# A change to a kernel

A Trainium2 kernel in raw Bass. Each change is traced through the code before it is run; then its result is given, and at the end why.

## The inputs

From the reference program:

~~~python
D_MODEL = 1024
BATCH = 1
SEQ = 256
DEPTH = 2
N_A_LAYERS = (DEPTH + 1) // 2
N_B_LAYERS = DEPTH // 2
DIFF_HEAD_DIM = 64
DIFF_V_DIM = 2 * DIFF_HEAD_DIM
DIFF_HEADS = D_MODEL // DIFF_V_DIM
MOBA_HEAD_DIM = 64
MOBA_HEADS = D_MODEL // MOBA_HEAD_DIM
MOBA_BLOCK = 256
MOBA_TOPK = 3
D_FF = 4 * D_MODEL
REL_BUCKETS = 32
REL_MAX_DIST = 128
REL_HEADS = 2 * DIFF_HEADS
Q_BLOCK = 128
DEEPNORM_ALPHA = (2 * DEPTH) ** 0.25
DEEPNORM_BETA = (8 * DEPTH) ** -0.25
LN_EPS = 1e-5
DEPTH_2 = 1
RET_HEADS = 4
RET_DK = 256
RET_DV = 256
RET_CHUNK = 128
MLA_HEADS = 8
MLA_NOPE = 128
MLA_ROPE = 64
MLA_V = 128
MLA_Q_LORA = 384
MLA_KV_LORA = 256
ATTN_BLOCK = 128
ROPE_THETA = 10000.0
N_GROUPS = 4
EXPERTS_PER_GROUP = 8
TOP_K = 2
D_EXPERT = 256
EPS = 1e-6
RET_QK_W = RET_HEADS * RET_DK
RET_V_W = RET_HEADS * RET_DV
MLA_V_W = MLA_HEADS * MLA_V
SPLITS = [RET_QK_W, RET_QK_W, RET_V_W, RET_V_W, MLA_Q_LORA, MLA_KV_LORA, MLA_ROPE, D_MODEL, D_MODEL]
IN_W = sum(SPLITS)
def setup_inputs(seed=0):
    out = dict(first_inputs(seed))
    for name, value in second_inputs(seed + 1).items():
        if name != "x":
            out[name + "_2"] = value
    return out
def setup_inputs(seed=0):
    import zlib
    import numpy as np
    out = dict(_drawn_inputs(seed))
    spreads = {}
    factors = {'lam_a': 8.0,
     'subln_a': 7.066,
     'b_ada_2': 2.784,
     'norm1_2': 6.261,
     'norm2_2': 4.839,
     'q_norm_2': 8.0,
     'kv_norm_2': 8.0,
     'b_grp_2': 6.046,
     'b_exp_2': 5.93,
     'final_norm_2': 2.834}
    for name, (base, spread) in spreads.items():
        noise = np.random.default_rng([zlib.crc32(name.encode()), seed]).standard_normal(out[name].shape)
        drawn = base * np.exp(spread * noise) if base else spread * noise
        out[name] = __import__('jax').numpy.asarray(drawn.astype(out[name].dtype))
    for name, factor in factors.items():
        out[name] = (out[name] * factor).astype(out[name].dtype)
    return out
~~~

## The kernel

This version passes the check below. Parts that the changes do not touch are left out, as marked.

~~~python
import math
from contextlib import ExitStack
import numpy as np
import concourse.bass as bass
from concourse import mybir
D = 1024
KT = D // 128
SEQ = 256
QT = SEQ // 128
D_FF = 4096
PAIRS = D_FF // 256
RING = 4
# ... lines 13 to 80 left out
def program(nc, A):
# ... lines 82 to 84 left out
    with ctx:
        def sb(name, shape, dt=f32):
            return ctx.enter_context(nc.sbuf_tensor(name, shape, dt))
# ... lines 88 to 98 left out
        h_tm = sb("h_tm", [128, QT, D])
        with nc.sbuf_tensor("u_rows", [128, QT, D], f32) as u_rows:
            u_tm = u_rows
        x_hi = sb("x_hi", [128, KT, SEQ], f32r)
        x_lo = sb("x_lo", [128, KT, SEQ], f32r)
        hid_hi = sb("hid_hi", [128, 2, 2, SEQ], f32r)
        hid_lo = sb("hid_lo", [128, 2, 2, SEQ], f32r)
        q_t = sb("q_t", [128, KT, SEQ])
        o_tm = sb("o_tm", [128, QT, D])
        big = sb("big", [128, 6144])
        scr = sb("scr", [128, 2, 1536])
        mod = sb("mod", [128, 6144])
# ... lines 111 to 118 left out
        modc = sb("modc", [128, 2, 8])
# ... lines 120 to 125 left out
        brow = sb("brow", [1, 64])
# ... lines 127 to 130 left out
        rstd = sb("rstd", [128, 8])
# ... lines 132 to 136 left out
        def con(name, rows=128):
            if name in LATE_AT:
                a, b = LATE_AT[name]
                if name == "mask":
                    return late_mask
                return stage[:, :, :].rearrange("p a b -> p (a b)")[:, a:b]
            a, b = CONST_AT[name]
            return consts[0:rows, a:b]
        ident = con("ident")
# ... lines 146 to 159 left out
        merged = q_t[:, :, :].rearrange("p (q a) t -> p q (a t)", q=2)
        lat = o_tm[:, :, 0:896]
        lat_t = scr[:, 1, 0:1280].rearrange("p (c t) -> p c t", c=5)
        st_ret = scr[:, 0, :].rearrange("p (h k) -> p h k", h=4)
        o_mla = mod[:, 0:2048].rearrange("p (q n) -> p q n", q=2)
        xe = k_t
        room = [0, 0]
        def carve(part, *dims):
            size = math.prod(dims)
            at = room[part]
            room[part] += size
            assert room[part] <= 1536
            names = "abc"[:len(dims)]
            piece = scr[:, part, at:at + size]
            if len(dims) == 1:
                return piece
            pattern = f"p ({' '.join(names)}) -> p {' '.join(names)}"
            return piece.rearrange(pattern, **dict(zip(names[:-1], dims[:-1])))
        sel, gsel = (carve(0, QT, 128) for _ in range(2))
        hid_e = carve(0, 256)
        silu_e = carve(0, 256)
        turned = carve(0, 512)
        y_hi, y_lo = (x_lo[:, 4 * i:4 * i + 4, :].rearrange("p (a b) t -> p a (b t)", a=2) for i in range(2))
        place_t = hid_hi[:, 0, 0, :]
        w3_slots = [stage[:, :, :].rearrange("p a b -> p (a b)"), mod[:, 0:2048], big[:, 0:2048], big[:, 2048:4096]]
        w2_slots = [big[:, 4096:6144], v_tm[:, :, :].rearrange("p a b -> p (a b)"), mod[:, 2048:4096],
                    o_tm[:, :, :].rearrange("p a b -> p (a b)")]
        upto = carve(1, QUADS, QUADS)
        steps_of = carve(1, QUADS, ROUNDS)
        limits, most, counts = (carve(1, 8) for _ in range(3))
        tabs_f = carve(1, 8 + 72)
        base_f = carve(1, 72)
        shift_f = carve(1, 72)
        passed = q_t[:, 0:3, :].rearrange("p a b -> p (a b)")[:, 0:576].rearrange("p (i s) -> p i s", s=QUADS)
        lg_groups = carve(1, QT, 4)
# ... lines 195 to 200 stand in the diff
        now = sb("now", [128, 8])
        gate_now = sb("gate_now", [128, 8])
        slot_gate = sb("slot_gate", [128, 1])
        warm = sb("warm", [128, 1])
        squares = scr[:, 0, 0:1024]
        y_f = [k_t[:, 4 * half:4 * half + 4, 128:256] for half in range(2)]
        x_pair = x_hi, x_lo
        def tiles_of_halves():
            return [(slice(4 * half, 4 * half + 4), slice(q * 128, (q + 1) * 128)) for half in range(2)
# ... lines 210 to 215 left out
        def head_banks(c):
            return pp[:, :, :] if c >= 6 else acc[:, 2 * (c % 2):2 * (c % 2) + 2, :]
        def head_bank(c, m):
            return head_banks(c)[:, m, :]
        acc = ctx.enter_context(nc.psum_tensor("acc", [128, 4, 512], f32))
        pp = ctx.enter_context(nc.psum_tensor("pp", [128, 2, 512], f32))
        tp = ctx.enter_context(nc.psum_tensor("tp", [128, 2, 512], f32))
        ret_bank = [acc[:, i, :] for i in (0, 2, 1, 3)]
        up_bank, turn_bank, y_bank = pp[:, 0, :], pp[:, 1, :], (tp[:, 0, :], tp[:, 1, :])
        def sem(name):
            return ctx.enter_context(nc.semaphore(name))
        w_full = [sem(f"w_full{i}") for i in range(RING)]
        w1_here = [sem(f"w1_here{e}") for e in range(4)]
        ada_full = [sem(f"ada_full{i}") for i in range(2)]
        S = {n: sem(n) for n in """
            w_used half_used hi_ready lo_ready xf_ready x_split xh_ready part_ready tile_ready sq_done late_in mask_in consts_in x_in relb_in vec_in lam_in onehot_in rowsg_in rowsb_in small_in badd_in
            relb_set vecrow_set bias_mm bias_copied bias_dram bias_in vec_mm vec_done
            tp_ready tp_done tp_split x_ready v_done q_done k_done sc_ready nmax_ready exp_done attw_ready o_ready o_done
            oms_done osq_ready osq_rstd o_scaled ln_stat ln_rstd ln_out h_done up_ready relu_done hid_ready hid_used
            dve_chain act_chain pool_chain lam_ready lam_exp lam_done c_silu ada_step ada_done mod_mm mod_done modc_done
# ... lines 236 to 242 stand in the diff
        block = ctx.enter_context(nc.Block())
        def w_row_tiles(w, kt, cols):
            return w[kt * 128:(kt + 2) * 128, cols].rearrange("(k p) n -> p k n", p=128)
        def w_cols(w, cols):
            return w[:, cols].rearrange("(k p) n -> p k n", p=128)
        def raw_half(b, k):
            s = ring[:, slot_of(b), :]
            if B_C <= b < B_RQK:
# ... lines 251 to 271 left out
        def _(sp):
            def load(b, src, at=0):
                n = src.shape[1] * src.shape[2]
                if b >= RING:
                    old = b - RING
                    if is_split(old):
                        sp.wait_ge(S["lo_ready"], half_index(old, 1) + 1)
                    else:
                        sp.wait_ge(S["w_used"], whole_index(old) + 1)
                dst = ring[:, slot_of(b), 0:n].rearrange("p (k n) -> p k n", k=src.shape[1])
                sp.dma_start(dst, src).then_inc(w_full[slot_of(b)], 16)
            def cols(a, n):
                return slice(a, a + n)
            sp.dma_start(consts[:, :], A["consts"]).then_inc(S["consts_in"], 16)
            sp.dma_start(h_tm[:, :, :], A["x"][0, :, :].rearrange("(q p) n -> p q n", p=128)).then_inc(S["x_in"], 16)
            for layer in range(2):
# ... lines 288 to 307 left out
                for j in range(PAIRS):
# ... lines 309 to 311 left out
                    if layer == 1 and j == 4:
                        for x in range(2):
                            sp.dma_start(ukv[x], A["w_ukv_2"][0, 128 * x:128 * x + 128, :]).then_inc(S["ukv_in"], 16)
# ... lines 315 to 321 left out
            for i in range(3):
                w = A["w_uq_2"][0, i * 128:(i + 1) * 128, :].rearrange("p (h c) -> p h c", c=192)
                load(B_UQ + i, w[:, :, 0:128])
                for x in range(2):
                    sp.dma_start(ring[:, slot_of(B_UQ + i), 1024 + 256 * x:1280 + 256 * x]
# ... lines 327 to 333 left out
            def load_part(dst, src, done):
                sp.dma_start(dst.rearrange("p (k n) -> p k n", k=src.shape[1]), src).then_inc(done, 16)
# ... lines 336 to 341 left out
            for b, w, c in ((B_RV, w_in, 2048), (B_RG, w_in, 3072), (B_GR, w_in, 4800), (B_GM, w_in, 5824),
                            (B_RO, A["w_ret_o_2"][0, :, :], 0), (B_MO, A["w_mla_o_2"][0, :, :], 0)):
                for i in range(4):
                    half, k = divmod(i, 2)
                    load(b + i, w[512 * k:512 * k + 512, cols(c + 512 * half, 512)].rearrange("(k p) n -> p k n", p=128))
                    if b + i == B_GR + 1:
                        sp.wait_ge(S["st_ready"], 4)
                        load_w3(0, 0)
                    elif b + i == B_RO + 2:
                        sp.wait_ge(S["yret_ready"], QT)
                        load_w3(0, 2)
                    elif b + i == B_MO + 1:
                        sp.wait_ge(S["xh_ready"], 20)
                        load_w3(0, 1)
            for i in range(4):
                load(B_WO + i, w_row_tiles(A["w_out_2"][0, :, :], 2 * i, cols(0, D)))
                if i == 1:
                    sp.wait_ge(S["ret_merged"], 2 * QT)
                    load_w3(0, 3)
            sp.wait_ge(S["mla_merged"], 2 * QT)
            load_w2(0, 0)
            for i in range(4):
                sp.wait_ge(S["lo_ready"], half_index(B_WO + i, 1) + 1)
                load_w1(0, slot_of(B_WO + i))
            sp.wait_ge(S["half_used"], half_index(B_WO + 3, 1) + 1)
            load_w2(0, 1)
# ... lines 368 to 373 stand in the diff
            for s in range(1, QUADS):
                done = sp.value_load(tabs[0:1, s - 1:s], min_val=1, max_val=CHUNKS)
                sp.wait_ge(S["w3_used"], done)
                for e in range(4):
                    load_w3(s, e)
                sp.wait_ge(S["w2_used"], done)
                for e in range(4):
                    load_w2(s, e)
                if s + 1 < QUADS:
                    sp.wait_ge(S["w1_moved"], 4 * s + 1)
                    for e in range(4):
                        load_w1(s + 1, e)
            for i in range(2 * QT):
                q, half = divmod(i, 2)
                cols = slice(512 * half, 512 * half + 512)
                sp.wait_ge(S["out_ready"], i + 1)
                sp.dma_start(A["out"][0, q * 128:(q + 1) * 128, cols], h_tm[:, q, cols]).then_inc(S["out_stored"], 16)
            sp.wait_ge(S["out_stored"], 32 * QT)
        @block.gpsimd
        def _(pool):
            n = [0]
            def link(ins):
                n[0] += 1
                ins.then_inc(S["pool_chain"], 1)
                pool.wait_ge(S["pool_chain"], n[0])
# ... lines 399 to 411 left out
            pool.dma_start(brow[0:1, 0:4], A["b_grp_2"]).then_inc(S["small_in"], 16)
            pool.dma_start(brow[0:1, 4:36], A["b_exp_2"]).then_inc(S["small_in"], 16)
            link(pool.memset(mod[:, :], 0.0))
            pool.dma_start(mod[0:1, :], A["b_ada_2"]).then_inc(S["badd_in"], 16)
# ... lines 416 to 445 left out
            pool.wait_ge(S["r_out"], 1)
# ... lines 447 to 452 left out
            pool.dma_start(w_rt[:, :, 0:4], A["w_grp_2"][0, :, :].rearrange("(k p) n -> p k n", p=128))\
                .then_inc(S["small_in"], 16)
            pool.dma_start(w_rt[:, :, 4:36], A["w_exp_2"][0, :, :].rearrange("(k p) n -> p k n", p=128))\
# ... lines 456 to 464 left out
            pool.wait_ge(S["trips_ready"], 1)
# ... lines 466 to 474 left out
        def _(pe):
# ... lines 476 to 499 left out
            def busy(count, bank=pp[:, 1, :]):
                for _ in range(count):
                    pe.matmul(bank[:, 0:CONST_COLS], ident, consts[:, :], start=True, stop=True)
# ... lines 503 to 524 left out
            def tokens_out(b, freed=None, by_tile=False, before=lambda i, j: None, cuts=(0, 512, 1024)):
                def part(i, j, q):
                    k, half = divmod(j, 2)
                    kt = 2 * i + k
# ... lines 529 to 543 left out
                if by_tile:
# ... lines 545 to 549 left out
                    last.then_inc(S["tile_ready"], 1)
# ... lines 551 to 554 left out
            def tile_first_out(b, turn, filler, cuts=(0, 512, 1024)):
                def part(i, j, q):
                    k, half = divmod(j, 2)
                    kt = 2 * i + k
# ... lines 559 to 587 left out
            def halves_out(b, x, freed=None, before=lambda i, k: None):
                for i in range(4):
# ... lines 590 to 592 left out
                    for k in range(2):
                        before(i, k)
                        half_ready(b + i, k)
                        for e in range(2):
                            kt = 4 * (i % 2) + 2 * k + e
# ... lines 598 to 603 left out
            def features_out(b, bank, before=lambda j: None):
                for j in range(4):
# ... lines 606 to 609 left out
                    for i in range(4):
                        kt = 4 * k + i
# ... lines 612 to 629 left out
            turned_at = {}
# ... lines 631 to 653 left out
            def attention(layer):
                b = B_ATT[layer]
                def vectors(i, j):
                    if layer == 0 and (i, j) == (3, 0):
                        pe.wait_ge(S["vec_in"], 16 * len(VEC))
                        pe.transpose(pp[:, 1, 0:128], vec_rows[:, :], ident).then_inc(S["vec_mm"], 1)
# ... lines 660 to 802 left out
            pe.matmul(pp[0:16, 0, :], relb[:, :], onehot, start=True, stop=True).then_inc(S["bias_mm"], 1)
# ... lines 804 to 826 left out
            pe.wait_ge(S["r_row0"], 1)
            tile_to_feature_major(o_tm, 0)
            def turn_second():
                pe.wait_ge(S["r_out"], 1)
# ... lines 831 to 932 left out
            for h in range(4):
                bank = ret_bank[h]
                pe.wait_ge(S["rv_done"], 2 * (h // 2 + 1))
                for c in range(2):
                    pe.matmul(bank[:, 0:256], k_t[:, 2 * h + c, 0:128], q_t[:, 2 * h + c, :],
                              start=(c == 0), stop=(c == 1))
                for c in range(2):
                    last = pe.matmul(bank[:, 256:384], k_t[:, 2 * h + c, 128:256], q_t[:, 2 * h + c, 128:256],
# ... lines 941 to 953 left out
            def turn_y(i, k):
                if (i, k) in ((1, 1), (2, 1)):
                    pe.wait_ge(S["yret_ready"], i)
                turn_tile(o_tm, i, k)
# ... lines 958 to 974 left out
            def out_part(i, k, half, q):
                kt, tok = 2 * i + k, slice(q * 128, (q + 1) * 128)
                return product(acc[:, 2 * q + half, :], (late_pair[0][:, kt, tok], late_pair[1][:, kt, tok]),
                               w_parts(B_WO + i, k, slice(512 * half, 512 * half + 512)),
                               start=(kt == 0), stop=(kt == 7))
# ... lines 980 to 998 left out
            last.then_inc(S["tile_ready"], 1)
            for half in range(2):
                for i in range(2, 4):
                    for k in range(2):
                        last = out_part(i, k, half, 1)
                        if half == 1:
                            last.then_inc(S["half_used"], 1)
                if half == 0:
                    last.then_inc(S["tile_ready"], 1)
# ... lines 1008 to 1031 stand in the diff
            pe.matmul(pp[:, 0, 32:64], con("tri"), picked[:, 1, :], start=False, stop=True)
            pe.matmul(pp[:, 0, 64:96], con("ones"), picked[:, 0, :], start=True, stop=False)
            pe.matmul(pp[:, 0, 64:96], con("ones"), picked[:, 1, :], start=False, stop=True).then_inc(S["pos_ready"], 1)
            def gather(half):
                for j in range(4):
                    f = slice(512 * half + 128 * j, 512 * half + 128 * j + 128)
                    for q in range(QT):
# ... lines 1039 to 1044 stand in the diff
            gather(1)
            residual_in(1)
            pe.wait_ge(S["trips_ready"], 1)
            chunks = pe.value_load(tabs[0:1, 7:8], min_val=QUADS, max_val=CHUNKS)
            def combine(half, stop=False, tiles=range(QT)):
                for q in tiles:
                    for y in (y_hi, y_lo):
                        last = pe.matmul(acc[:, 2 * q + half, :], place_t[:, 128 * q:128 * q + 128], y[:, half, :],
                                         start=False, stop=stop and y is y_lo)
                return last
            def up(part, weight):
                for kt in range(KT):
                    for e in range(4):
                        last = pe.matmul(up_bank[32 * e:32 * e + 32, 256 * part:256 * part + 256],
                                         xe[:, kt, 32 * e:32 * e + 32], weight(e, slice(256 * kt, 256 * kt + 256)),
                                         start=(kt == 0), stop=(kt == KT - 1))
# ... lines 1061 to 1100 left out
        def _(act):
            groups = [0]
            def copied(dsts, scales=None, shifts=None):
# ... lines 1104 to 1107 left out
                for i, dst in enumerate(dsts):
                    n = dst.shape[1] if len(dst.shape) == 2 else dst.shape[1] * dst.shape[2]
                    src = tp[:, g % 2, off:off + n]
                    if len(dst.shape) == 3:
                        src = src.rearrange("p (a b) -> p a b", a=dst.shape[1])
                    if scales is None:
                        last = act.activation(dst, src, ACT.Copy)
                    elif shifts is None:
                        last = act.activation(dst, src, ACT.Identity, scale=scales[i])
                    else:
                        last = act.activation(dst, src, ACT.Identity, scale=scales[i], bias=shifts[i])
                    off += n
                last.then_inc(S["tp_done"], 1)
            def to_feature_major(dst, scale=None, shift=None, fast=True):
                for q in range(QT):
                    for half in range(2):
                        fs = range(4 * half, 4 * half + 4)
                        if scale is None:
                            copied([dst[:, 4 * half:4 * half + 4, q * 128:(q + 1) * 128]])
                        else:
                            copied([dst[:, f, q * 128:(q + 1) * 128] for f in fs], [scale(f) for f in fs],
                                   None if shift is None else [shift(f) for f in fs])
            inputs = [0]
            plain = [0]
            def to_input_plain(scale=None, parts=None, count=4, out=x_hi, order=halves_of_tiles()):
# ... lines 1133 to 1155 left out
            def high_part(b, k):
# ... lines 1157 to 1162 left out
                act.activation(shaped(high_half(b, k), raw), raw, ACT.Copy).then_inc(S["hi_ready"], 1)
# ... lines 1164 to 1177 left out
            act.activation(bias_rows, pp[0:16, 0, :], ACT.Copy).then_inc(S["bias_copied"], 1)
# ... lines 1179 to 1188 left out
            def attention(layer):
                b = B_ATT[layer]
                high(b + 2, n=2)
                if layer == 0:
                    act.wait_ge(S["vec_mm"], 1)
                    act.activation(vec[:, :], pp[:, 1, 0:128], ACT.Copy).then_inc(S["vec_done"], 1)
# ... lines 1195 to 1234 left out
                scale = lam_s[:, 1:2] if layer == 0 else None
# ... lines 1236 to 1275 left out
            def norm_root(i, q):
                act.wait_ge(S["ln_stat"], QT * i + q + 1)
                act.activation(rstd[:, q:q + 1], sr[:, q:q + 1], ACT.Sqrt).then_inc(S["ln_rstd"], 1)
# ... lines 1279 to 1294 left out
            def mlp(layer):
                b = B_MLP[layer]
                for v in range(PAIRS):
# ... lines 1298 to 1301 left out
                    act.activation(relu[:, v % 2, :], pp[:, v % 2, :], ACT.Relu).then_inc(S["relu_done"], 1)
# ... lines 1303 to 1313 left out
            def mod_rows(part):
                for half in range(2):
                    at = 2048 + 1024 * part + 512 * half
                    act.wait_ge(S["mod_mm"], 2 * part + half + 2)
                    act.activation(mod[:, at:at + 512], pp[:, half, :], ACT.Copy).then_inc(S["mod_done"], 1)
# ... lines 1319 to 1325 left out
            def mixer_root(q):
                act.wait_ge(S["r_stat"], q + 1)
                act.activation(rstd[:, 2 + q:3 + q], sr[:, 2 + q:3 + q], ACT.Sqrt).then_inc(S["r_rstd"], 1)
            def mixer_input(*halves):
                to_input(lambda f: modc[:, 1, f:f + 1], lambda f: modc[:, 0, f:f + 1], halves)
            def mixer_squares(q):
                act.wait_ge(S["rows_ready"], q + 1)
# ... lines 1333 to 1336 left out
            act.wait_ge(S["r_rstd"], 1)
            act.activation(o_tm[:, 0, :], h_tm[:, 0, :], ACT.Identity, scale=rstd[:, 2:3]).then_inc(S["r_row0"], 1)
# ... lines 1339 to 1346 left out
            for q in range(QT):
                act.activation(lat[:, q, 0:384], acc[:, 2 * q, 0:384], ACT.Copy)
                act.activation(lat[:, q, 384:640], acc[:, 2 * q + 1, 0:256], ACT.Copy)
                for x in range(2):
                    last = act.activation(lat[:, q, 640 + 128 * x:768 + 128 * x].rearrange("p (r c) -> p r c", r=4),
                                          acc[:, 2 * q + 1, 256 + 32 * x:288 + 32 * x].unsqueeze(1)
                                          .to_broadcast([128, 4, 32]), ACT.Copy)
            last.then_inc(S["lat_copied"], 1)
            act.wait_ge(S["lat_stat"], 1)
            act.activation(rstd[:, 0:4], sr[:, 0:4], ACT.Sqrt).then_inc(S["lat_rstd"], 1)
# ... lines 1357 to 1363 left out
            for pair in range(4):
                act.wait_ge(S["uq_ready"], pair + 1)
                act.activation(qn_t[:, 2 * pair:2 * pair + 2, :].rearrange("p a b -> p (a b)"), pp[:, pair % 2, :],
                               ACT.Copy).then_inc(S["uq_done"], 1)
            act.wait_ge(S["uq_done"], 6)
            for pair in range(4):
                act.wait_ge(S["uq_ready"], 6 + pair + 1)
                act.activation(kn_t[:, 2 * pair:2 * pair + 2, :].rearrange("p a b -> p (a b)"), pp[:, pair % 2, :],
                               ACT.Copy).then_inc(S["uq_done"], 1)
            high(rqk_block(3))
            act.wait_ge(S["ukv_used"], 1)
            banks_out(v_mla, ACT.Copy, S["vmla_done"])
# ... lines 1376 to 1391 left out
            def values_out(half):
                used(B_RV + 2 * half + 1)
                act.wait_ge(S["rk_done"], 4)
                half_out(half, v_tm, ACT.Copy, S["rv_done"])
# ... lines 1396 to 1399 left out
            for h in range(4):
                act.wait_ge(S["y_ready"], h + 1)
                act.activation(o_tm[:, :, 256 * h:256 * h + 256], ret_bank[h].rearrange("p (a b) -> p a b", a=2),
                               ACT.Copy).then_inc(S["y_done"], 1)
            act.wait_ge(S["hn_stat"], 1)
            act.activation(rstd[:, :], sr[:, :], ACT.Sqrt).then_inc(S["hn_rstd"], 1)
# ... lines 1406 to 1437 left out
            used(B_RO + 3)
            to_input_plain(count=2, out=late_pair[0], order=tiles_of_halves())
            high(B_WO, n=2)
            to_input_plain(count=2, out=late_pair[0], order=tiles_of_halves())
            high(B_WO + 2, n=2)
            def router_squares(q):
                act.wait_ge(S["res_ready"], q + 1)
                act.activation(squares, h_tm[:, q, :], ACT.Square, accum_out=sv[:, 6 + q:7 + q])\
                    .then_inc(S["sq2_done"], 1)
# ... lines 1447 to 1456 stand in the diff
            act.activation(warm[:, :], rstd[:, 0:1], ACT.Sqrt)
# ... lines 1458 to 1468 stand in the diff
                                      accum_out=group_sum[:, q:q + 1])
            last.then_inc(S["lg_exp"], 1)
            act.wait_ge(S["lg_m2"], 1)
            act.activation(ratio, gap, ACT.Exp).then_inc(S["lg_e2"], 1)
            def take_gathered(half):
                act.activation(xe[:, 4 * half:4 * half + 4, 0:128], y_bank[half].rearrange("p (a b) -> p a b", a=4),
                               ACT.Copy).then_inc(S["xe_done"], 1)
            for half in range(2):
                act.wait_ge(S["xe_ready"], half + 1)
                take_gathered(half)
            act.wait_ge(S["trips_ready"], 1)
            chunks = act.value_load(tabs[0:1, 7:8], min_val=QUADS, max_val=CHUNKS)
            with act.Fori(0, chunks) as i:
# ... lines 1482 to 1486 left out
                act.activation(turned[:, 0:256], turn_bank[:, 0:256], ACT.Copy)
                act.activation(turned[:, 256:512], turn_bank[:, 256:512], ACT.Copy,
# ... lines 1489 to 1492 left out
                act.activation(y_hi[:, 0, :].rearrange("p (a b) -> p a b", a=4), y_f[0], ACT.Copy)\
                    .then_inc(S["y0_done"], 1)
                act.wait_ge(S["y1_scaled"], i + 1)
                act.activation(y_hi[:, 1, :].rearrange("p (a b) -> p a b", a=4), y_f[1], ACT.Copy)\
                    .then_inc(S["y1_done"], 1)
            act.activation(warm[:, :], slot_gate[:, :], ACT.Sqrt)
            for q in range(QT):
                act.wait_ge(S["r_stat"], 4 + q + 1)
                act.activation(rstd[:, q:q + 1], sr[:, q:q + 1], ACT.Sqrt).then_inc(S["r_rstd"], 1)
        @block.vector
        def _(dve):
            n = [0]
            def link(ins):
                n[0] += 1
                ins.then_inc(S["dve_chain"], 1)
                dve.wait_ge(S["dve_chain"], n[0])
# ... lines 1509 to 1516 left out
            def split_plain(scale=None, parts=None, count=4, out=x_pair, order=halves_of_tiles()):
                at = plain[0] % 4
                for place in (order[at:at + count] if parts is None else map(quarter, parts)):
# ... lines 1520 to 1523 left out
                    src = tp[:, g % 2, :].rearrange("p (a b) -> p a b", a=hi.shape[1])
                    if scale is None:
                        last = dve.tensor_tensor(lo, src, hi, ALU.subtract)
                    else:
                        last = dve.scalar_tensor_tensor(lo, src, scale, hi, ALU.mult, ALU.subtract)
# ... lines 1529 to 1553 left out
            def ada(start, end):
                for i in range(start, end):
# ... lines 1556 to 1562 left out
                    part = mod[:, j * 1024:(j + 1) * 1024]
                    dve.scalar_tensor_tensor(part, stage[:, i % 2, :], act_c[:, k:k + 1], part, ALU.mult, ALU.add)\
# ... lines 1565 to 1587 left out
            def attention(layer):
# ... lines 1589 to 1633 left out
                if layer == 0:
# ... lines 1635 to 1637 left out
                    dve.tensor_reduce(lam_s[:, 0:2], lam_t[:, :, :], AX.X, ALU.add).then_inc(S["lam_ready"], 1)
# ... lines 1639 to 1660 left out
                scale = lam_s[:, 1:2] if layer == 0 else None
# ... lines 1662 to 1796 left out
            def last_norm(q):
# ... lines 1798 to 1800 left out
                dve.scalar_tensor_tensor(h_tm[:, q, :], o_tm[:, q, :], rstd[:, q:q + 1], rows_b,
                                         ALU.mult, ALU.add).then_inc(S["rows_ready"], 1)
# ... lines 1803 to 1808 left out
            def mixer_stat(q):
# ... lines 1810 to 1812 left out
                dve.reciprocal(sr[:, 2 + q:3 + q], sv[:, at]).then_inc(S["r_stat"], 1)
# ... lines 1814 to 1827 left out
            dve.wait_ge(S["r_rstd"], 2)
            dve.tensor_scalar(o_tm[:, 1, :], h_tm[:, 1, :], rstd[:, 3:4], None, ALU.mult).then_inc(S["r_out"], 1)
            split_input(3)
            low(B_C + 1, n=5)
            def rotate(out1, out2, bank, cos, sin, done, count, tmp):
# ... lines 1833 to 1838 left out
                dve.tensor_tensor(out2, a[:, 1, :], b[:, 0, :], ALU.add).then_inc(done, 1)
# ... lines 1840 to 1919 left out
            for h in range(4):
                dve.wait_ge(S["sret_ready"], h + 1)
                decay = con("decay")[:, 256 * h:256 * h + 256]
# ... lines 1923 to 1927 left out
            for q in range(QT):
                for h in range(4):
                    last = dve.bn_stats(st6[:, 4 * q + h, 0, :], o_tm[:, q, 256 * h:256 * h + 256])
# ... lines 1931 to 1934 left out
            link(dve.tensor_scalar(sv[:, :], mv[:, :, 1], EPS, None, ALU.add))
            dve.reciprocal(sr[:, :], sv[:, :]).then_inc(S["hn_stat"], 1)
            dve.wait_ge(S["hn_rstd"], 1)
            for q in range(QT):
                for h in range(4):
                    j = 4 * q + h
                    cols = slice(256 * h, 256 * h + 256)
                    last = dve.tensor_scalar(o_tm[:, q, cols], o_tm[:, q, cols], mv[:, j, 0:1], rstd[:, j:j + 1],
# ... lines 1943 to 1946 left out
            for q in range(QT):
                dve.tensor_tensor(o_tm[:, q, :], o_tm[:, q, :], rg[:, q, :], ALU.mult).then_inc(S["yret_ready"], 1)
# ... lines 1949 to 1955 left out
            def merge_ret(half):
# ... lines 1957 to 1959 left out
                for q in range(QT):
                    dve.tensor_tensor(merged[:, q, cols], acc[:, 2 * q + half, :], gate_r[:, q, cols], ALU.mult)\
                        .then_inc(S["ret_merged"], 1)
            def merge_mla(half):
# ... lines 1964 to 1967 left out
                for q in range(QT):
                    dve.tensor_tensor(gate_m[:, q, cols], acc[:, 2 * q + half, :], gate_m[:, q, cols], ALU.mult)\
                        .then_inc(S["mla_taken"], 1)
                for q in range(QT):
                    dve.wait_ge(S["mla_taken"], QT * half + q + 1)
                    dve.tensor_tensor(merged[:, q, cols], merged[:, q, cols], gate_m[:, q, cols], ALU.add)\
# ... lines 1974 to 1982 left out
            link(dve.scalar_tensor_tensor(mod[:, 4096:5120], mod[:, 4096:5120], 1.0, rows_g, ALU.add, ALU.mult))
# ... lines 1984 to 1991 left out
            low(B_WO + 2, n=2)
            def residual(q):
                bank = acc[:, 2 * q:2 * q + 2, :].rearrange("p a b -> p (a b)")
                link(dve.tensor_tensor(o_tm[:, q, :], bank, mod[:, 2048:3072], ALU.mult))
                dve.tensor_tensor(h_tm[:, q, :], h_tm[:, q, :], o_tm[:, q, :], ALU.add).then_inc(S["res_ready"], 1)
            def residual_half(q, half):
                cols = slice(512 * half, 512 * half + 512)
                link(dve.tensor_tensor(o_tm[:, q, cols], acc[:, 2 * q + half, :],
                                       mod[:, 2048 + 512 * half:2560 + 512 * half], ALU.mult))
# ... lines 2001 to 2036 stand in the diff
                return t.unsqueeze(2).to_broadcast([128, QT, 4])
            order8 = con("order").unsqueeze(1).to_broadcast([128, 8, 8])
            order4 = con("order")[:, 0:4].unsqueeze(1).to_broadcast([128, QT, 4])
            dve.tensor_reduce(group_top, lg_groups, AX.X, ALU.max)
            link(dve.tensor_reduce(best1, lg_experts, AX.X, ALU.max))
            dve.tensor_tensor(group_ordered, lg_groups, of_tiles(group_top), ALU.is_equal)
            link(dve.tensor_tensor(ordered, lg_experts, of_groups(best1), ALU.is_equal))
            dve.tensor_scalar(group_top, group_top, -1.0, None, ALU.mult).then_inc(S["lg_max"], 1)
            dve.tensor_tensor(group_ordered, group_ordered, order4, ALU.mult)
# ... lines 2046 to 2050 left out
            link(dve.scalar_tensor_tensor(rest, first_at, NEG, lg_experts, ALU.mult, ALU.add))
            link(dve.tensor_reduce(best2, rest, AX.X, ALU.max))
            dve.tensor_tensor(gap, best2, best1, ALU.subtract).then_inc(S["lg_m2"], 1)
# ... lines 2054 to 2057 left out
            link(dve.tensor_tensor(rest, first_at, second_at, ALU.add))
            of_expert = "p q (g e) -> p (q g) e"
            chosen = group_one.rearrange("p q g -> p (q g)")
            dve.tensor_tensor(picked.rearrange(of_expert, e=8), rest, of_groups(chosen), ALU.mult)\
                .then_inc(S["mask_ready"], 1)
            dve.wait_ge(S["pos_ready"], 1)
            pos = pp[:, 0, 0:64].rearrange("p (q e) -> p q e", q=2)
            iota = con("iota")
# ... lines 2066 to 2073 left out
            link(dve.scalar_tensor_tensor(of_tile(now), pos[:, :, 0:4], 1.0, picked[:, :, 0:4], ALU.add, ALU.mult))
            select()
            dve.scalar_tensor_tensor(posn, pos, 1.0, picked, ALU.add, ALU.mult)
            totals = pp[:, 0, 64:96].rearrange("p (s e) -> p s e", e=4)
# ... lines 2078 to 2080 left out
            link(dve.tensor_reduce(counts, steps_of, AX.X, ALU.add))
            link(dve.tensor_tensor(steps_of, upto, counts.unsqueeze(1).to_broadcast([128, QUADS, QUADS]), ALU.mult))
            ends, quad_f = tabs_f[:, 0:8], tabs_f[:, 8:80]
            link(dve.tensor_reduce(ends, steps_of, AX.X, ALU.add))
            every_end = ends.unsqueeze(1).to_broadcast([128, 72, QUADS])
            link(dve.tensor_tensor(passed, iota.unsqueeze(2).to_broadcast([128, 72, QUADS]), every_end, ALU.is_ge))
            link(dve.tensor_reduce(quad_f, passed, AX.X, ALU.add))
            link(dve.tensor_scalar(quad_f, quad_f, float(QUADS - 1), None, ALU.min))
            dve.tensor_copy(tabs[:, :], tabs_f).then_inc(S["trips_ready"], 1)
# ... lines 2090 to 2093 left out
            dve.wait_ge(S["lg_e2"], 1)
            dve.wait_ge(S["lg_exp"], 1)
            dve.reciprocal(group_sum, group_sum)
            link(dve.tensor_scalar(first_gate, ratio, 1.0, None, ALU.add))
# ... lines 2098 to 2103 left out
            link(dve.tensor_tensor(gates.rearrange(of_expert, e=8), first_at, second_at, ALU.add))
            link(dve.tensor_copy(of_tile(gate_now), gates[:, :, 0:4]))
            dve.wait_ge(S["trips_ready"], 1)
            chunks = dve.value_load(tabs[0:1, 7:8], min_val=QUADS, max_val=CHUNKS)
            base = n[0]
            with dve.Fori(0, chunks) as i:
# ... lines 2110 to 2122 left out
                by_row, by_part = "p (j k) -> p j k", "p (k j) -> p j k"
                dve.tensor_tensor(hid_e.rearrange(by_part, k=2), silu_e.rearrange(by_row, k=2),
                                  up_bank[:, 256:512].rearrange(by_row, k=2), ALU.mult).then_inc(S["hid_done"], 1)
                dve.wait_ge(S["turned_done"], i + 2)
                dve.tensor_scalar(place_t, turned[:, 256:512], 0.0, None, ALU.is_gt)
                for half in range(2):
                    dve.wait_ge(S["y0_ready" if half == 0 else "w2_used"], i + 1)
                    last_row = mod[:, 5120 + 512 * half:5632 + 512 * half].rearrange("p (a b) -> p a b", a=4)
# ... lines 2131 to 2146 left out
            def final_stats(q):
# ... lines 2148 to 2152 left out
                dve.reciprocal(sr[:, q:q + 1], sv[:, q:q + 1]).then_inc(S["r_stat"], 1)
            def final_rows(q):
                dve.wait_ge(S["r_rstd"], 4 + q + 1)
# ... lines 2156 to 2214 left out
~~~

## The check

Each version is built for the chip and then run in the instruction-level simulator with its race detector on. The run must end, and the outputs must be finite and agree with the reference within bounds. A version can fail by a data race, a semaphore race, a deadlock, NaN or inf, wrong values, a read of memory that it has not written, or a refusal by the build. The simulator fills memory that was never written with NaN and refuses most reads of bytes that still belong to an earlier tile.

## Change 1, to the kernel above

~~~diff
--- before.py
+++ after.py
@@ -195,6 +195,7 @@
         lg_experts, first_at, second_at, ordered, rest = (carve(1, 8, 8) for _ in range(5))
         best1, top_at, best2, gap, ratio, first_gate, second_gate = (carve(1, 8) for _ in range(7))
         group_ordered, group_one, group_exp = (carve(1, QT, 4) for _ in range(3))
+        lg_shift = carve(1, 36)
         group_top, group_at, group_sum = (carve(1, QT) for _ in range(3))
         gates, picked, posn = (carve(1, QT, EXPERTS) for _ in range(3))
         w_rt = carve(1, KT, 36)
@@ -236,7 +237,7 @@
             lat_copied lat_stat lat_rstd lat_done rq_done rk_done uqr_in ukv_in ukv_used kpe_done uq_ready uq_done pe_done vmla_done
             rv_done sret_ready st_ready y_ready y_done hn_stat hn_rstd rg_done gr_done yret_ready ret_merged gm_done
             mla_taken mla_merged wo_done out_stored out_ready
-            r_stat r_rstd rows_ready r_row0 r_out res_ready sq2_done u_ready u_done lg_ready lg_copied lg_max lg_exp lg_m2 lg_e2 mask_ready pos_ready trips_ready
+            r_stat r_rstd rows_ready r_row0 r_out res_ready m_ready sq2_done u_done cols_mm cols_done crow_mm crow_done lg_ready lg_copied lg_max lg_exp lg_m2 lg_e2 mask_ready pos_ready trips_ready
             sel_ready gsel_ready xe_ready xe_done w1_full w1_moved w1_used w3_used w2_used w3_full w2_full silu_done hid_done turn_ready turned_done y0_ready y0_scaled y1_scaled y0_done y1_done y0_low y1_low
             sums_ready final_chain
             """.split()}
@@ -368,6 +369,7 @@
             for e in range(4):
                 load_w1(1, e)
             sp.wait_ge(S["u_done"], QT)
+            sp.wait_ge(S["lg_ready"], 1)
             load_w2(0, 3)
             load_w2(0, 2)
             sp.wait_ge(S["trips_ready"], 1)
@@ -1008,24 +1010,45 @@
             pe.wait_ge(S["small_in"], 64)
             pe.wait_ge(S["mod_done"], 8)
             def turn_rows(q):
-                pe.wait_ge(S["u_ready"], q + 1)
+                pe.wait_ge(S["m_ready"], q + 1)
                 tile_to_feature_major(o_tm, q)
                 return groups[0]
-            def logits(q, turned_at):
+            def logits(q, turned_at, between=lambda: None):
                 for kt in range(KT):
                     if kt % 4 == 0:
                         emptied(turned_at - 2 + kt // 4)
-                    pe.matmul(pp[:, q, 0:36], q_t[:, kt, q * 128:(q + 1) * 128], w_rt[:, kt, :],
-                              start=(kt == 0), stop=False)
-                return pe.matmul(pp[:, q, 0:36], con("ones", 1), brow[0:1, 0:36], start=False, stop=True)
+                    if kt == 4:
+                        between()
+                    last = pe.matmul(pp[:, q, 0:36], q_t[:, kt, q * 128:(q + 1) * 128], w_rt[:, kt, :],
+                                     start=(kt == 0), stop=(kt == KT - 1))
+                return last
+            def shift_columns():
+                for k in range(KT):
+                    last = pe.matmul(acc[:, 0, k:k + 1], mod[0:1, 3072 + 128 * k:3200 + 128 * k],
+                                     con("ones", 1)[:, 0:1], start=True, stop=True)
+                last.then_inc(S["cols_mm"], 1)
+            def shift_row():
+                pe.wait_ge(S["cols_done"], 1)
+                for k in range(KT):
+                    pe.matmul(acc[0:1, 1, 0:36], modc[:, 0, k:k + 1], w_rt[:, k, :], start=(k == 0), stop=False)
+                pe.matmul(acc[0:1, 1, 0:36], con("ones", 1)[:, 0:1], brow[0:1, 0:36], start=False, stop=True)\
+                    .then_inc(S["crow_mm"], 1)
+            def every_row():
+                pe.wait_ge(S["crow_done"], 1)
+                pe.matmul(pp[:, 0, 64:100], con("ones", 1), brow[0:1, 0:36], start=True, stop=True)\
+                    .then_inc(S["crow_mm"], 1)
             def residual_in(q):
                 for half in range(2):
                     pe.matmul(acc[:, 2 * q + half, :], ident, h_tm[:, q, 512 * half:512 * half + 512],
                               start=True, stop=False)
-            for q in range(QT):
-                last = logits(q, turn_rows(q))
-            last.then_inc(S["lg_ready"], 1)
+            tile0 = turn_rows(0)
+            shift_columns()
+            logits(0, tile0)
+            tile1 = turn_rows(1)
+            shift_row()
+            logits(1, tile1, every_row).then_inc(S["lg_ready"], 1)
             residual_in(0)
+            busy(2, tp[:, 0, :])
             pe.wait_ge(S["mask_ready"], 1)
             pe.matmul(pp[:, 0, 0:32], con("tri"), picked[:, 0, :], start=True, stop=True)
             pe.matmul(pp[:, 0, 32:64], con("ones"), picked[:, 0, :], start=True, stop=False)
@@ -1039,6 +1062,7 @@
                         last = pe.matmul(y_bank[half][:, 128 * j:128 * j + 128], u_tm[:, q, f], sel[:, q, :],
                                          start=(q == 0), stop=(q == 1))
                 last.then_inc(S["xe_ready"], 1)
+            busy(1, tp[:, 0, :])
             pe.wait_ge(S["u_done"], QT)
             pe.wait_ge(S["sel_ready"], 1)
             gather(0)
@@ -1447,10 +1471,6 @@
             def router_root(q):
                 act.wait_ge(S["r_stat"], 2 + q + 1)
                 act.activation(rstd[:, q:q + 1], sr[:, q:q + 1], ACT.Sqrt).then_inc(S["r_rstd"], 1)
-            def router_rows(q):
-                act.wait_ge(S["u_ready"], q + 1)
-                act.activation(u_tm[:, q, :].rearrange("p (k j) -> p j k", k=KT),
-                               o_tm[:, q, :].rearrange("p (j k) -> p j k", k=KT), ACT.Copy).then_inc(S["u_done"], 1)
             def router_turned(q):
                 for half in range(2):
                     copied([q_t[:, 4 * half:4 * half + 4, q * 128:(q + 1) * 128]])
@@ -1458,11 +1478,15 @@
             router_squares(0)
             router_root(0)
             router_turned(0)
+            act.wait_ge(S["cols_mm"], 1)
+            act.activation(modc[:, 0, :], acc[:, 0, 0:8], ACT.Copy).then_inc(S["cols_done"], 1)
             router_squares(1)
             router_root(1)
-            router_rows(0)
             router_turned(1)
-            router_rows(1)
+            act.wait_ge(S["crow_mm"], 1)
+            act.activation(brow[0:1, 0:36], acc[0:1, 1, 0:36], ACT.Copy).then_inc(S["crow_done"], 1)
+            act.wait_ge(S["crow_mm"], 2)
+            act.activation(lg_shift, pp[:, 0, 64:100], ACT.Copy).then_inc(S["crow_done"], 1)
             act.wait_ge(S["lg_max"], 1)
             for q in range(QT):
                 last = act.activation(group_exp[:, q, :], lg_groups[:, q, :], ACT.Exp, bias=group_top[:, q:q + 1],
@@ -2001,36 +2025,43 @@
                 return dve.tensor_tensor(h_tm[:, q, cols], h_tm[:, q, cols], o_tm[:, q, cols], ALU.add)
             def scale(q):
                 dve.wait_ge(S["res_ready"], q + 1)
-                link(dve.tensor_tensor(o_tm[:, q, :], h_tm[:, q, :], mod[:, 4096:5120], ALU.mult))
+                dve.tensor_tensor(o_tm[:, q, :], h_tm[:, q, :], mod[:, 4096:5120], ALU.mult).then_inc(S["m_ready"], 1)
             def shift(q):
+                by_row, by_tile = "p (j k) -> p j k", "p (k j) -> p j k"
+                dve.wait_ge(S["m_ready"], q + 1)
                 dve.wait_ge(S["r_rstd"], 2 + q + 1)
-                dve.scalar_tensor_tensor(o_tm[:, q, :], o_tm[:, q, :], rstd[:, q:q + 1], mod[:, 3072:4096],
-                                         ALU.mult, ALU.add).then_inc(S["u_ready"], 1)
+                dve.scalar_tensor_tensor(u_tm[:, q, :].rearrange(by_tile, k=KT), o_tm[:, q, :].rearrange(by_row, k=KT),
+                                         rstd[:, q:q + 1], mod[:, 3072:4096].rearrange(by_row, k=KT),
+                                         ALU.mult, ALU.add).then_inc(S["u_done"], 1)
             def router_stat(q):
                 at = slice(6 + q, 7 + q)
                 dve.wait_ge(S["sq2_done"], q + 1)
                 link(dve.tensor_scalar(sv[:, at], sv[:, at], 1.0 / D, EPS, ALU.mult, ALU.add))
                 dve.reciprocal(sr[:, q:q + 1], sv[:, at]).then_inc(S["r_stat"], 1)
-            dve.wait_ge(S["tile_ready"], 1)
-            residual(0)
-            scale(0)
             quads, rounds = (con("iota")[:, 0:n] for n in (QUADS, ROUNDS))
             link(dve.tensor_scalar(limits, rounds, float(SLOTS), None, ALU.mult))
             link(dve.tensor_tensor(upto, quads.unsqueeze(2).to_broadcast([128, QUADS, QUADS]),
                                    quads.unsqueeze(1).to_broadcast([128, QUADS, QUADS]), ALU.is_ge))
+            dve.wait_ge(S["tile_ready"], 1)
+            residual(0)
+            scale(0)
             router_stat(0)
             dve.wait_ge(S["tile_ready"], 2)
             link(residual_half(1, 0))
-            shift(0)
             used(B_WO + 3)
             residual_half(1, 1).then_inc(S["res_ready"], 1)
             scale(1)
             router_stat(1)
+            shift(0)
             shift(1)
             dve.wait_ge(S["lg_ready"], 1)
+            dve.wait_ge(S["crow_done"], 2)
             for q in range(QT):
-                dve.tensor_copy(lg_groups[:, q, :], pp[:, q, 0:4])
-            link(dve.tensor_copy(lg_experts[:, :, :].rearrange("p (q g) e -> p q (g e)", q=QT), pp[:, :, 4:36]))
+                dve.scalar_tensor_tensor(lg_groups[:, q, :], pp[:, q, 0:4], rstd[:, q:q + 1], lg_shift[:, 0:4],
+                                         ALU.mult, ALU.add)
+                last = dve.scalar_tensor_tensor(lg_experts[:, 4 * q:4 * q + 4, :].rearrange("p g e -> p (g e)"),
+                                                pp[:, q, 4:36], rstd[:, q:q + 1], lg_shift[:, 4:36], ALU.mult, ALU.add)
+            link(last)
             def of_groups(t):
                 return t.unsqueeze(2).to_broadcast([128, 8, 8])
             def of_tiles(t):
~~~

### Trace

1. The hunks in order.
- Carve: `lg_shift = carve(1, 36)`; the names after it move up 36 words.
- Semaphores: `u_ready` leaves; `m_ready`, `cols_mm`, `cols_done`, `crow_mm`, `crow_done` arrive.
- SP: waits `lg_ready` >= 1 after `u_done`, before `load_w2(0, 3)` (o_tm) and `load_w2(0, 2)` (mod 2048:4096).
- PE: transposes the unshifted o_tm; new matmuls go to acc banks 0 and 1 and pp bank 0 columns 64:100; `busy` writes tp bank 0.
- ACT: `router_rows` leaves; copies into modc, brow and lg_shift arrive.
- DVE: `scale` signals `m_ready`; `shift` writes u_tm; limits/upto move earlier; logits become `pp * rstd + lg_shift`.

2. Does the carve fit? `upto` is 64. `limits` holds 8 and receives `rounds`, so ROUNDS = 8 and `steps_of` is 64. Then 24 + 80 + 72 + 72 + 8 + 320 + 56 + 24 + 36 + 6 + 192 + 288 follow. The total is 1306 words, under the asserted 1536. `lg_shift` lies at 784:820 and `w_rt` moves from 982:1270 to 1018:1306. `lat_t` covers 0:1280, so `w_rt` overlapped it before the change and overlaps it still. Words 1280:1306 are newly used; no printed line names another user of them. The waits before the w_rt load are partly left out.

3. Does the algebra hold? The old row was `o*rstd + shift`, times W, plus bias. The new value is `rstd*(o @ W) + (shift @ W + bias)`. `shift_columns` puts feature 128k+p in column k, and w_rt is loaded as `(k p) n -> p k n`, the same order. The sum lands on one row, and `every_row` copies it to 128 rows with a ones column. The result is the same up to fp32 rounding.

4. Accumulation flags. Each of the eight `start=True` column matmuls clears the bits of acc bank 0. The Trainium skill's PSUM page says only bits are cleared, not data, so columns already written survive, and none accumulates later. `shift_row` opens one group in acc bank 1 (k = 0), adds k = 1..7 and then the bias. `every_row` comes at kt = 4 of `logits(1)`, whose open group is in pp bank 1; its start clears pp bank 0, where `logits(0)` has already finished. No group is broken.

5. Are acc banks 0 and 1 free? DVE's `residual(0)` reads both through a linked instruction, then `scale(0)` raises `m_ready` to 1. PE waits for that in `turn_rows(0)`. Meanwhile `residual_half(1, ...)` reads banks 2 and 3. ACT reads bank 0 after `cols_mm`; PE passes `cols_done` >= 1 before `shift_row`. ACT reads bank 1 after `crow_mm` >= 1; PE passes `crow_done` >= 1 in `every_row`. Hence `residual_in(0)` overwrites both banks only after their reads.

6. pp bank 0. ACT reads columns 64:100 after `crow_mm` >= 2 while PE writes pp bank 1, then acc and tp. DVE waits `lg_ready` and `crow_done` >= 2, so ACT and DVE do not meet there. PE next writes pp 0 after `mask_ready`, which follows DVE's logit reads.

7. tp bank 0 under `busy`. With two groups per tile, `logits(1)` calls `emptied(turned_at - 2)` at kt = 0 and `emptied(turned_at - 1)` at kt = 4. The body of `emptied` is left out, but by its indices it covers both last copies. `gather(0)` overwrites the dummy results from the same engine, and ACT reads only after `xe_ready`.

8. Can the new waits lock? ACT: squares 0, root 0, turned 0, `cols_mm`, squares 1, root 1, turned 1, `crow_mm` 1, then 2. PE: turn 0, columns, logits 0, turn 1, row, logits 1 with `every_row` inside. DVE reaches `scale(1)` after `router_stat(0)`, which needs squares 0 only. `router_stat(1)` needs squares 1, after `cols_mm`, which PE issues right after turn 0. `crow_done` 1 follows turned 1, whose transposes precede `shift_row`. Both `crow_mm` increments are PE's and the second waits on `crow_done` 1, so no wait is ambiguous. The order has no cycle.

9. Same-engine DVE hazards. `scale` lost its link, but `shift` has `dve.wait_ge(S["m_ready"], q + 1)`. `scale(1)` reads h_tm after `res_ready` 2, and `residual_half(1, 0)` is linked. The four logit writes are followed by `link(last)`; does that cover the first three? The PSUM page calls the VectorE queue strict FIFO, and the wait on the last one's completion stands between them and the reductions, so the instructions are not adjacent without a wait.

10. u_tm and x_hi. `u_rows` is released before x_hi, of equal size, is allocated, so they may share bytes. DVE's `shift(0)` is now the writer, placed after `used(B_WO + 3)`, `residual_half(1, 1)` and the `r_rstd` 3 wait. Squares 1 on ACT depend on `res_ready` 2, but `shift(0)` itself is also behind `router_stat(1)` (sq2_done 2). PE's final `half_used` increment marks the end of its reads of the output operand. Gather waits `u_done` QT.

11. The removed ACT copy carried the o_tm read; o_tm is now read by DVE (`u_done`) and by PE transposes. SP waits both `u_done` 2 and `lg_ready` 1 before reloading o_tm and mod 2048:4096. PE's read of mod row 0 also precedes `lg_ready`. Does the old modc have readers left? Its mixer uses precede the transposes that PE and ACT have long consumed. brow is rewritten only after the matmul reading it raises `crow_mm`.

12. limits/upto move ahead of `tile_ready`, into scr part 1 words 0:64 (upto) and 128:136 (limits). `lat_t` was consumed by the latent products, which feed the merges that DVE has already passed. No later printed user exists.

13. Operands: each logit instruction has one PSUM tensor, one SBUF tensor and an fp32 [128,1] scalar, all starting at partition 0. The K = 1 and M = 1 matmuls start at partition 0 and fit a bank. rstd columns 0 and 1 hold until `final_stats`. Four more semaphores stay within the 256 on the core, of which some are reserved, as far as the lists show.

14. The forecast is a pass. The riskiest access is DVE's earlier write of u_tm over x_hi, closed by `used(B_WO + 3)` and the `sq2_done` 2 wait; next is the reload of o_tm, closed by `sp.wait_ge(S["lg_ready"], 1)`. What remains open is the shifted end of w_rt beyond 1280, behind lines left out.

Verdict before the run: it passes the check (chance of passing: 84 in 100).

### Result

The version passed the check. It also gave the right result on a Trainium2 chip.

## Why change 1 passed

A near version failed with a data race:

~~~text
RaceCondition: Single-core race (core 0)
WRITE(o_tm) without proper synchronization with prior op READ(o_tm) which is PE instruction #5244, but this WRITE is only synchronized with PE instructions through #5235. The current op is SDMA packets on HWDGE queue of SP (qSPDynamicHW) engines 0,1,2,3,4,5,6,7,8,9,10,11,12,13,14,15 (#163 on engine 0).
Prior Instruction I-6741 :  PE Matmult wait:S[tp_done]>=53 out=[dt.float32@tp_set:[[1024, 128], [1, 128]]] in=[dt.float32@consts_set:[[464, 128], [1, 128]], dt.float32@o_tm_set+1024:[[2048, 128], [1, 128]]] start_tensor_calc=True stop_tensor_calc=True is_transpose=True tile_size=(128, 128) tile_position=(0, 0) 
[cut]
~~~

From that version to this one:

~~~diff
--- before.py
+++ after.py
@@ -370,4 +370,5 @@
                 load_w1(1, e)
             sp.wait_ge(S["u_done"], QT)
+            sp.wait_ge(S["lg_ready"], 1)
             load_w2(0, 3)
             load_w2(0, 2)
~~~

Deciding rule, from the message and the code: a DMA may overwrite a buffer that another engine's instructions read only after a semaphore that follows every such read.

`w2_slots[3]` is `o_tm`, so `load_w2(0, 3)` overwrites it. PE reads the same bytes in `tile_to_feature_major(o_tm, q)`. In the kernel before, `u_done` came from ACT's `router_rows(1)`, placed after `router_turned(1)`. ACT therefore took PE's transposes before `u_done` reached `QT`, which covered the DMA.

Now DVE's `shift(q)` raises `u_done`. It waits on `m_ready` and `r_rstd`, and neither shows that PE has read tile 1. What restores the order is `sp.wait_ge(S["lg_ready"], 1)`. `lg_ready` is raised by the last matmul of `logits(1, tile1, every_row)`, after the transposes of `turn_rows(1)`. The Trainium skill says matmuls complete in program order.

The near version differs by that line alone. Its message names the pair: the SP queue's WRITE of `o_tm` against I-6741, a PE transpose reading `o_tm_set+1024`, the start of tile 1, with the WRITE synchronized only through PE #5235 while the read is #5244.

The version shown passed in the simulator and gave the right result on a Trainium2 chip. The near version on a chip: not run.

The trace in hindsight. Step 11 decided it: SP waits for `u_done` 2 and `lg_ready` 1 before reloading `o_tm`, and PE's transposes are among its readers. It did not say that the old `u_done` carried the transposes through `router_turned(1)`. Step 14 ranked this access second, behind the write of `u_tm`.

Recounted: 1306 words of 1536, `lg_shift` at 784:820, four semaphores net.

Step 7 rested on the unprinted body of `emptied`, and step 10 on that of `used`. Step 2 left open `w_rt` past word 1280; the simulator pass settles that no race or wrong value arises there in the run.

To carry over. When a completion semaphore moves to another engine, list every read that the old increment covered through earlier waits, other engines' reads included, and check that each wait before a reuse of the buffer still covers them.
